# A change to a kernel

A Trainium2 kernel in raw Bass. Each change is traced through the code before it is run; then its result is given, and at the end why.

## The inputs

From the reference program:

~~~python
D_MODEL = 1024
BATCH = 1
SEQ = 128
DEPTH = 2
DEC_BATCH = 1
DEC_SEQ = 512
PAST_LEN = 128
GRID_W = 64
H_A = 4
D_A = 64
H_B = 4
D_B = 128
CONV_K = 5
CHUNK = 64
H_C = 4
D_C = 128
WIN_R = 8
WIN_C = 16
N_EXPERTS = 16
D_EXPERT = 1024
EC_FACTOR = 2
Q_BLOCK = 128
ROPE_BASE = 10000.0
EPS = 1e-6
NEG = -1e30
W_A = H_A * 2 * D_A
W_B = H_B * D_B
W_C = H_C * D_C
SPLIT_SIZES = (W_A, W_A, W_A,
               W_B, W_B, W_B, W_B,
               2 * H_B, 2 * H_B,
               W_C, W_C, W_C,
               D_MODEL, D_MODEL, D_MODEL)
D_IN = 3 * W_A + 4 * W_B + 4 * H_B + 3 * W_C + 3 * D_MODEL
kernel_name = 'hybrid_diffusion_prefix_trunk_step'
_drawn_inputs = setup_inputs
def setup_inputs(seed: int = 0) -> dict:
    key = jax.random.key(seed)
    keys = iter(jax.random.split(key, 40))
    def nrm(shape, scale):
        return jax.random.normal(next(keys), shape, jnp.float32) * scale
    D = D_MODEL
    dt = jnp.exp(jax.random.uniform(next(keys), (DEPTH, 2, H_B), jnp.float32, math.log(1e-3), math.log(1e-1)))
    return {
        'x_prompt': nrm((BATCH, SEQ, D), 1.0),
        'x_sample': nrm((DEC_BATCH, DEC_SEQ, D), 1.0),
        'c': nrm((DEC_BATCH, D), 1.0),
        'cache_diff_k': nrm((DEC_BATCH, DEPTH, PAST_LEN, H_A, 2 * D_A), 1.0),
        'cache_diff_v': nrm((DEC_BATCH, DEPTH, PAST_LEN, H_A, 2 * D_A), 1.0),
        'cache_na_k': nrm((DEC_BATCH, DEPTH, PAST_LEN, H_C, D_C), 1.0),
        'cache_na_v': nrm((DEC_BATCH, DEPTH, PAST_LEN, H_C, D_C), 1.0),
        'state_delta': nrm((DEC_BATCH, DEPTH, 2, H_B, D_B, D_B), 0.1),
        'c_ctx': nrm((D,), 1.0),
        'w_ada': nrm((DEPTH, D, 6 * D), 0.5 * D ** -0.5),
        'b_ada': nrm((DEPTH, 6 * D), 0.02),
        'g_norm1': 1.0 + nrm((DEPTH, D), 0.02),
        'g_norm2': 1.0 + nrm((DEPTH, D), 0.02),
        'w_in': nrm((DEPTH, D, D_IN), D ** -0.5),
        'conv_w': nrm((DEPTH, CONV_K, 3 * W_B), CONV_K ** -0.5),
        'a_log': jnp.log(jax.random.uniform(next(keys), (DEPTH, 2, H_B), jnp.float32, 1.0, 16.0)),
        'dt_bias': jnp.log(jnp.expm1(dt)),
        'g_onorm': 1.0 + nrm((DEPTH, D_B), 0.02),
        'lam_qk': nrm((DEPTH, 4, D_A), 0.1),
        'g_subln': 1.0 + nrm((DEPTH, 2 * D_A), 0.02),
        'rpb': nrm((DEPTH, H_C, 2 * WIN_R - 1, 2 * WIN_C - 1), 0.1),
        'w_br_a': nrm((DEPTH, W_A, D), W_A ** -0.5),
        'w_br_b': nrm((DEPTH, W_B, D), W_B ** -0.5),
        'w_br_c': nrm((DEPTH, W_C, D), W_C ** -0.5),
        'w_out': nrm((DEPTH, D, D), D ** -0.5),
        'w_router': nrm((DEPTH, D, N_EXPERTS), D ** -0.5),
        'w_e_gate': nrm((DEPTH, N_EXPERTS, D, D_EXPERT), D ** -0.5),
        'w_e_up': nrm((DEPTH, N_EXPERTS, D, D_EXPERT), D ** -0.5),
        'w_e_down': nrm((DEPTH, N_EXPERTS, D_EXPERT, D), D_EXPERT ** -0.5),
        'g_final': 1.0 + nrm((D,), 0.02),
    }
def setup_inputs(seed=0):
    import zlib
    import numpy as np
    out = dict(_drawn_inputs(seed))
    spreads = {}
    factors = {'cache_na_k': 3.719,
     'cache_na_v': 3.182,
     'state_delta': 3.342,
     'g_norm2': 6.615,
     'g_onorm': 8.0,
     'g_subln': 8.0,
     'rpb': 64.0,
     'g_final': 8.555}
    for name, (base, spread) in spreads.items():
        noise = np.random.default_rng([zlib.crc32(name.encode()), seed]).standard_normal(out[name].shape)
        drawn = base * np.exp(spread * noise) if base else spread * noise
        out[name] = __import__('jax').numpy.asarray(drawn.astype(out[name].dtype))
    for name, factor in factors.items():
        out[name] = (out[name] * factor).astype(out[name].dtype)
    return out
~~~

## The kernel

This version passes the check below. Parts that the changes do not touch are left out, as marked.

~~~python
import math
from contextlib import ExitStack
import numpy as np
import concourse.bass as bass
from concourse import mybir
F32 = mybir.dt.float32
U32 = mybir.dt.uint32
ALU = mybir.AluOpType
ACT = mybir.ActivationFunctionType
AX = mybir.AxisListType.X
P = 128
D = 1024
KD = D // P
DEPTH = 2
TS, TP = 512, 128
T = TS + TP
NT = T // P
NTS = TS // P
H = 4
# ... lines 20 to 27 left out
GRID_W = 64
# ... lines 29 to 41 left out
BRANCHES = "bca"
# ... lines 43 to 74 left out
FIRST_UNITS = KD + 2
SIDE_SLOTS = [(_e, _w) for _e in range(1, NE + 1) for _w in "dm"]
PASSES = [range(0, 4), range(4, 6), range(6, 8)]
# ... lines 78 to 86 left out
XADDS = 10 + len(PASSES) * KD + 2
def side_at(slot):
    return [w for s, w in SIDE if s == slot]
def side_before(e):
    return sum(1 for s, w in SIDE if s != "rest" and s[0] < e)
assert PRE_CHUNKS % RING == 0 and NMOE % RING == 0
# ... lines 93 to 98 stand in the diff
def chunk_used(c):
    l, q = c // LAYER_CHUNKS, c % LAYER_CHUNKS
    if q < PRE_CHUNKS:
# ... lines 102 to 108 left out
for _n, _w in [("ident", P), ("tri", 2 * P), ("strict", 2 * P), ("blk16", P), ("m32", P), ("m64", P), ("m128", P),
               ("negm", GRID_W), ("cos", TS), ("sin", TS), ("eps", 1), ("fold", 2), ("iota", T)]:
# ... lines 111 to 113 left out
def constants():
# ... lines 115 to 125 left out
    col = np.arange(P)[:, None] % GRID_W
# ... lines 127 to 160 left out
    at, left, out = iter(fill_units()), 0, {}
# ... lines 162 to 181 left out
    out, at = {}, 0
# ... lines 183 to 192 left out
GROUPS = [(0, 0), (1, 3), (0, 1), (1, 2), (0, 2), (1, 1), (0, 3), (1, 0), (0, 4), (1, 4)]
NG = len(GROUPS)
ADDS = [g in ((0, 2), (1, 1), (0, 3), (1, 0), (1, 4)) for g in GROUPS]
# ... lines 196 to 202 stand in the diff
        self.nc, self.ctx = nc, ctx
    def __missing__(self, name):
# ... lines 205 to 217 left out
def build(nc, A, O):
    with ExitStack() as ctx:
        sig = Signals(nc, ctx)
        def sb(name, words):
            return ctx.enter_context(nc.sbuf_tensor(name, [P, words], F32))
        xT = sb("xT", KD * T)[:, :].rearrange("p (k t) -> p k t", k=KD)
# ... lines 224 to 239 left out
        arena = sb("arena", 26880)
# ... lines 241 to 243 left out
        ident = C("ident")
        def at(off, shape):
            n = int(np.prod(shape))
            v = arena[:, off:off + n]
            if len(shape) == 2:
                v = v.rearrange("p (a b) -> p a b", a=shape[0])
            if len(shape) == 3:
                v = v.rearrange("p (a b c) -> p a b c", a=shape[0], b=shape[1])
            return v
# ... lines 253 to 261 left out
        xflat = xT.rearrange("p k t -> p (k t)")
        stage = [xflat[:, 512 * i:512 * i + 512] for i in range(NSTAGE)]
        adarow = [at(7680, (512,)), xflat[:, 512 * NSTAGE:512 * NSTAGE + 512]]
# ... lines 265 to 268 left out
        K = [at(10240, (H, T)), xflat[:, H * T:2 * H * T].rearrange("p (h t) -> p h t", h=H)]
# ... lines 270 to 274 left out
        combx = [at(21504 + 512 * i, (NTS, P)) for i in range(2)]
# ... lines 276 to 278 left out
        rot = xflat[:, 512 * (NSTAGE + 1):512 * (NSTAGE + 1) + TS]
        osq = at(26624, (P,))
# ... lines 281 to 287 stand in the diff
        picked = [at(22528 + D * i, (D,)) for i in range(NROWS)]
        h2tok = at(15872, (NT, D))
# ... lines 290 to 301 left out
        xtok = at(0, (NT, D))
        crow = at(5120, (P,))
        ytok = at(0, (2, D))
        ps = [ctx.enter_context(nc.psum_tensor(f"unit{i}", [P, 512], F32)) for i in range(2)]
        W = [ctx.enter_context(nc.psum_tensor(f"work{i}", [P, 512], F32)) for i in range(6)]
# ... lines 307 to 309 left out
        xspill = nc.dram_tensor("x_spill", [DEPTH, P, KD * T], F32).ap()
        RPW = 2 * GRID_W - 1
        rpt = vrow[0:H * (2 * WIN_R - 1), 0:RPW]
        def h4(ap):
            return ap[:, :].rearrange("p (h c) -> p h c", h=H)
        def tile_t(t):
            return slice(t * P, (t + 1) * P)
# ... lines 317 to 332 left out
        def _(sp):
            def slot_free(c):
                if c >= RING:
                    name, value = chunk_used(c - RING)
                    sp.wait_ge(sig[name], value)
            def load(c, src, words=4096, n=512):
                slot_free(c)
                sp.dma_start(ring[:, c % RING, 0:words].rearrange("p (k n) -> p k n", n=n), src)\
                    .then_inc(sig[f"chunk{c % RING}_loaded"], 16)
            for l in range(DEPTH):
# ... lines 343 to 355 left out
                def store_plan(q):
# ... lines 357 to 360 left out
                    for j in range(5):
                        n = stage_no(name, i, j)
                        if (name, j) in ROTATED:
                            sp.wait_ge(sig["rotated"], len(ROTATED) * l + ROTATED.index((name, j)) + 1)
                        else:
                            sp.wait_ge(sig["unit_emptied"], unit_no(l, name, i, j) + 1)
# ... lines 367 to 375 left out
                def spilled(name, i=0):
                    last = stage_no(name, i, 4)
                    for d in range(NSTAGE):
                        n = (last - d + NSTAGE) // NSTAGE
                        sp.wait_ge(sig[f"stage{d}_stored"], 16 * (l * STAGED[d] + n))
                def back(dst, name, i, done):
                    sp.dma_start(dst, spill[l, (SPILLED + LATE).index((name, i))]).then_inc(sig[done], 16)
                def store_late(i):
                    to = spill[l, len(SPILLED) + i].rearrange("p (h t) -> p h t", h=H)
                    for j in range(5):
                        sp.wait_ge(sig["late_emptied"], 5 * (2 * l + i) + j + 1)
                        src, dst = lstage[i][j], to[:, j - 1, 0:TS] if j else to[:, :, TS:T]
                        sp.dma_start(dst, src if j else src.rearrange("p (h t) -> p h t", h=H))\
                            .then_inc(sig["late_stored"], 16)
                def flat(x):
                    return x.rearrange("p a b -> p (a b)")
                for q in range(8):
                    load_plan(q)
                sp.wait_ge(sig["h_scaled"], (2 * l + 1) * KD)
                sp.dma_start(xspill[l], xflat).then_inc(sig["x_moved"], 16)
# ... lines 396 to 399 left out
                sp.wait_ge(sig["state_updated"], NG * (l + 1))
                spilled("ka")
                back(flat(K[0]), "ka", 0, "k_loaded")
                back(flat(Q[0]), "qa", 0, "q_loaded")
                back(flat(aV), "va", 0, "v_loaded")
                load_plan(last + 3)
                store_plan(last)
                sp.wait_ge(sig["v_loaded"], 16 * (2 * l + 1))
                sp.dma_start(O["new_diff_v"][0, l].rearrange("t h d -> t (h d)"), aV[:, NTS, :])\
                    .then_inc(sig["new_v_stored"], 16)
                spilled(*SPILLED[-1])
                sp.wait_ge(sig["mod_ready"], 12 * (l + 1))
                back(flat(K[1]), "kc", 0, "k_loaded")
                sp.wait_ge(sig["delta_turned"], H * (l + 1))
                back(flat(Q[1]), "qc", 0, "q_loaded")
                store_late(0)
                load_plan(last + 4)
                sp.wait_ge(sig["attn_out"], NPV * (2 * l + 1))
                sp.wait_ge(sig["new_v_stored"], 16 * (2 * l + 1))
                back(flat(aV), "vc", 0, "v_loaded")
# ... lines 420 to 438 stand in the diff
                    w = A[dict(g="w_e_gate", u="w_e_up", d="w_e_down")[part[0]]][l, e].rearrange("(k p) n -> p k n", p=P)
                    half = int(part[1])
                    load(l * LAYER_CHUNKS + PRE_CHUNKS + q, w[:, 4 * half:4 * half + 4, :], n=D)
        @block.gpsimd
        def _(pool):
# ... lines 444 to 448 left out
            for l in range(DEPTH):
# ... lines 450 to 469 left out
                if l:
                    pool.wait_ge(sig["x_added"], l * XADDS)
# ... lines 472 to 485 left out
                for i, (kk, vv) in enumerate((("cache_diff_k", "cache_diff_v"), ("cache_na_k", "cache_na_v"))):
                    if i:
                        pool.wait_ge(sig["state_stored"], 32 * (l + 1))
                    pool.dma_start(ctok[i], A[kk][0, l]).then_inc(sig[f"cache{i}_loaded"], 16)
                    pool.dma_start(cval[i], A[vv][0, l]).then_inc(sig[f"cache{i}_loaded"], 16)
                pool.wait_ge(sig["rpb_padded"], 16 * (l + 1))
                for h in range(H):
# ... lines 493 to 495 left out
                    if h >= 2:
                        pool.wait_ge(sig["bias_used"], NTS * (l * H + h - 1))
                    off = (l * H + h) * (2 * WIN_R - 1) * GRID_W * RPW + GRID_W - 1
                    src = bass.AP(scr.tensor, off, [[RPW - 1, GRID_W], [GRID_W * RPW, 2 * WIN_R - 1], [1, GRID_W]])
                    for rr in range(2):
                        pool.dma_start(b[rr * GRID_W:(rr + 1) * GRID_W, rr:rr + 2 * WIN_R - 1, :], src)\
                            .then_inc(sig[f"bias{h % 2}_loaded"], 16)
                    pool.wait_ge(sig[f"bias{h % 2}_loaded"], 32 * (l * H // 2 + h // 2 + 1))
# ... lines 504 to 508 left out
                for e in range(NE):
                    if e >= NROWS:
                        pool.wait_ge(sig["rows_turned"], l * NE + e - NROWS + 1)
                    pool.indirect_dma_start(picked[e % NROWS][0:SL, :], None, h2rows[l],
                                            bass.IndirectOffsetOnAxis(token[:, e:e + 1], 0))\
                        .then_inc(sig[f"rows{e % NROWS}_loaded"], 16)
        @block.tensor
        def _(pe):
            mm = nc.tensor.matmul
            tr = nc.tensor.transpose
            unit = [0]
            def begin(n):
                if n >= 2:
                    pe.wait_ge(sig["unit_emptied"], n - 1)
                return ps[n % 2]
# ... lines 524 to 526 left out
            def used(ins):
                ins.then_inc(sig["unit_computed"], 1)
            def project(l, name, i, src, kk=KD, wait=None):
                c = chunk_no(l, name, i)
                w = chunk_in(c)
                bank = begin(unit_no(l, name, i))
# ... lines 533 to 539 left out
                for m in range(4):
                    bank = begin(unit_no(l, name, i, 1 + m))
# ... lines 542 to 545 left out
            def ada(l, a):
                w = chunk_in(chunk_no(l, "ada", a))
                big = begin(unit_no(l, "ada", a))
# ... lines 549 to 556 left out
            def fold(l, a):
                pe.wait_ge(sig["unit_emptied"], unit_no(l, "ada", a, 1))
                if l or a:
                    pe.wait_ge(sig["mod_ready"], 12 * l + a)
                for m in range(4):
                    last = mm(W[5][:, 2 * m:2 * m + 2], adarow[a >= 4][:, tile_t(m)], C("fold"), start=True, stop=True)
                last.then_inc(sig["ada_folded"], 1)
                yield
# ... lines 565 to 568 left out
            def modulate(l, a):
                for _ in ada(l, a):
                    pass
                if a:
                    for _ in fold(l, a - 1):
                        pass
            def fill_rows(l, name, i):
                w = chunk_in(chunk_no(l, name, i))
                bank = begin(unit_no(l, name, i))
# ... lines 578 to 585 left out
                for m in range(4):
                    bank = begin(unit_no(l, name, i, 1 + m))
# ... lines 588 to 593 left out
            def fill_tokens(l, name, i):
                w = chunk_in(chunk_no(l, name, i))
                for t in range(NT):
                    big = begin(unit_no(l, name, i, t))
# ... lines 598 to 620 left out
            def filler(l):
                for name, i in FILL:
                    if name == "ada":
                        yield from ada(l, i)
                    elif name == "fold":
                        yield from fold(l, i)
                    elif kind_of(name) == "tm":
# ... lines 628 to 630 left out
            def norm_sum(n, k):
                pe.wait_ge(sig["squared"], n * KD + k + 1)
                mm(W[0][:, :], ones[:, :], sqb[:, k % 2, 0:TS], start=k == 0, stop=k == KD - 1)
# ... lines 634 to 663 stand in the diff
                def fill(gap):
                    for _ in range(GAPS[gap]):
                        next(fills, None)
# ... lines 667 to 810 left out
                for br in range(2):
# ... lines 812 to 827 left out
                    def scores(i):
# ... lines 829 to 838 left out
                        else:
# ... lines 840 to 846 left out
                            if br == 0:
                                mm(s[1][:, :], q[1], k[1], start=True, stop=True)
                                pe.wait_ge(sig["ctx_scored"], H * NTS * l + i)
# ... lines 850 to 865 left out
                    def weigh(h):
# ... lines 867 to 873 left out
                        else:
                            pe.wait_ge(sig["probs_copied"], NA * nb + 1 + NTS * (h + 1))
# ... lines 876 to 899 left out
                def sub_sums():
# ... lines 901 to 904 left out
                    last.then_inc(sig["sub_summed"], 1)
                for s in BRANCHES:
                    for half in range(2):
                        if s == "a" and half == 0:
                            pe.wait_ge(sig["sub_scaled"], H * (l + 1))
# ... lines 910 to 916 stand in the diff
                    for m in range(4):
                        for k in range(KD):
# ... lines 919 to 924 stand in the diff
                            last = mm(bank[:, :], w[:, k, m * P:(m + 1) * P], merged[:, k, 0:TS],
                                      start=k == 0, stop=k == KD - 1)
                        used(last)
                        if half or m:
                            norm_sum(2 * l + 1, 4 * half + m - 1)
                norm_sum(2 * l + 1, KD - 1)
# ... lines 931 to 936 left out
                for t in range(NT):
                    last = tr(W[0][:, NE * t:NE * t + NE], affT[0:NE, tile_t(t)], ident[0:NE, 0:NE])
                last.then_inc(sig["logits_computed"], 1)
                pe.wait_ge(sig["aff_ready"], l + 1)
                for t in range(NTS):
                    tr(W[3][0:NE, tile_t(t)], aff[:, t, :], ident)
                tr(W[4][0:NE, 0:TP], aff[:, NTS, :], ident).then_inc(sig["aff_turned"], 1)
# ... lines 944 to 952 left out
                tr(W[0][0:SL, 0:NE], slot[0:NE, 0:SL], ident[0:NE, 0:NE]).then_inc(sig["slot_turned"], 1)
# ... lines 954 to 963 left out
                def turn_rows(e):
                    b = e % NROWS
                    pe.wait_ge(sig[f"rows{b}_loaded"], 16 * (l * len(range(b, NE, NROWS)) + e // NROWS + 1))
# ... lines 967 to 983 left out
                def side_free(n):
                    if n:
                        pe.wait_ge(sig["x_added"], XADDS * l + 10 + n)
                def expert_chunk(e, part):
# ... lines 988 to 991 left out
                    big, low = dict(g=(ps[0], W[3]), u=(ps[1], W[4]), d=(W[2], W[5]))[kind]
# ... lines 993 to 1059 left out
                for k in range(KD):
                    if k >= 1:
                        pe.wait_ge(sig["x_added"], XADDS * (l + 1) - KD + k - 1)
# ... lines 1063 to 1071 left out
            pe.wait_ge(sig["h_scaled"], (2 * DEPTH + 1) * KD)
# ... lines 1073 to 1081 left out
        def _(act):
            a_ = nc.scalar.activation
            ch = Chain(act, sig["act_chain"])
            eps = C("eps")
            act.dma_start(xtok[:, 0:NTS, :], A["x_sample"][0].rearrange("(t p) d -> p t d", p=P))\
                .then_inc(sig["x_loaded"], 16)
            act.dma_start(xtok[:, NTS, :], A["x_prompt"][0]).then_inc(sig["x_loaded"], 16)
# ... lines 1089 to 1091 left out
            def emptied(ins):
                ins.then_inc(sig["unit_emptied"], 1)
            def copy_context(n, dst, f=ACT.Copy):
                emptied(a_(dst, h4(unit(n)), f))
            def copy_unit(n, dst, f=ACT.Copy):
                emptied(a_(dst, unit(n)[:, :], f))
            def ada(l, a):
                n = unit_no(l, "ada", a)
                big = unit(n)
                emptied(a_(adarow[a >= 4], big[:, :], ACT.Copy))
            def fold(l, a):
                act.wait_ge(sig["ada_folded"], 12 * l + a + 1)
                a_(mod[:, 4 * a:4 * a + 4, :], W[5][:, 0:8].rearrange("p (m g) -> p m g", g=2), ACT.Copy)\
                    .then_inc(sig["mod_ready"], 1)
            def square(n, k):
                if k >= 2:
                    act.wait_ge(sig["square_summed"], n * KD + k - 1)
                a_(sqb[:, k % 2, :], xT[:, k, :], ACT.Square).then_inc(sig["squared"], 1)
            def root(n):
                act.wait_ge(sig["square_summed"], (n + 1) * KD)
                act.wait_ge(sig["consts_loaded"], 16)
                a_(rt[:, 0, 0:TS], W[0][:, :], ACT.Sqrt, bias=eps, scale=1.0 / D)
# ... lines 1114 to 1129 stand in the diff
                ada(l, a)
            def shift(n, base):
                for k in range(KD):
                    act.wait_ge(sig["h_scaled"], n * KD + k + 1)
                    for g, cols in GRP:
                        last = a_(hT[:, k, cols], hT[:, k, cols], ACT.Identity, bias=mod[:, base + k, g:g + 1])
# ... lines 1136 to 1151 stand in the diff
                        if name == "fold":
                            fold(l, i)
                            continue
                        if name == "ada":
                            act.wait_ge(sig["x_moved"], 16 * (2 * l + 1))
                            ada(l, i)
                            continue
                        n = stage_no(name, i, j)
                        if n < NSTAGE:
                            act.wait_ge(sig["x_moved"], 16 * (2 * l + 1))
                        else:
                            act.wait_ge(sig[f"stage{n % NSTAGE}_stored"], 16 * (l * STAGED[n % NSTAGE] + n // NSTAGE))
                        copy_unit(unit_no(l, name, i, j), stage[n % NSTAGE])
# ... lines 1165 to 1186 left out
                a_(gt2_, gt2_, ACT.Ln, bias=1.0).then_inc(sig["dt_log"], 1)
# ... lines 1188 to 1209 left out
                a_(rt[:, 1, TS:T], W[3][:, 0:TP], ACT.Sqrt, bias=eps).then_inc(sig["qk_rooted"], 1)
# ... lines 1211 to 1224 left out
                for i, (d, t) in enumerate(GROUPS):
                    n = NG * l + i
                    act.wait_ge(sig["gdiff_ready"], n + 1)
                    a_(gE, gE, ACT.Exp, scale=-1.0).then_inc(sig["decay_ready"], 1)
# ... lines 1229 to 1235 left out
                    a_(gLT, h4(W[0]), ACT.Copy).then_inc(sig["lt_ready"], 1)
# ... lines 1237 to 1239 left out
                    a_(gD2, h4(W[1]), ACT.Copy).then_inc(sig["powers_copied"], 1)
                    drain((i, 2))
                    act.wait_ge(sig["powers_computed"], 3 * n + 2)
                    a_(gD4, h4(W[1]), ACT.Copy).then_inc(sig["powers_copied"], 1)
                    drain((i, 3))
                    act.wait_ge(sig["powers_computed"], 3 * n + 3)
                    a_(gD2T, h4(W[1]), ACT.Copy).then_inc(sig["powers_copied"], 1)
# ... lines 1247 to 1249 left out
                    a_(gD, h4(W[1]), ACT.Copy).then_inc(sig["s0_ready"], 1)
                    drain((i, 6))
                    for s in range(3):
                        act.wait_ge(sig["merge_computed"], 2 * (3 * n + s) + 1)
                        a_(gD2, h4(W[2]), ACT.Copy).then_inc(sig["y_ready"], 1)
# ... lines 1255 to 1257 left out
                    a_(gDT, h4(W[1]), ACT.Copy, scale=-1.0).then_inc(sig["w_ready"], 1)
                    drain((i, 13))
                    act.wait_ge(sig["vnew_computed"], n + 1)
                    a_(gD4, h4(W[0]), ACT.Copy).then_inc(sig["vnew_ready"], 1)
# ... lines 1262 to 1265 left out
                a_(orms, orms, ACT.Sqrt, bias=eps, scale=1.0 / P).then_inc(sig["o_rooted"], 1)
                for d in range(2):
                    act.wait_ge(sig["state_updated"], NG * (l + 1))
                    act.dma_start(O["new_state_delta"][0, l, d].rearrange("h k v -> k h v"), state[2 + d])\
                        .then_inc(sig["state_stored"], 16)
                drain(("o", 4))
# ... lines 1272 to 1279 stand in the diff
                    nb = 2 * l + br
                    act.wait_ge(sig["keys_turned"], nb + 1)
                    a_(ckT, h4(W[3]), ACT.Copy)
# ... lines 1283 to 1288 left out
                    def exps(i):
# ... lines 1290 to 1295 left out
                        if h < 0:
                            for g in range(H):
                                for c in range(2 - br):
                                    j = 2 * g + c
                                    last = a_(prob[p][:, c, tile_t(g)], s[c][:, tile_t(g)], ACT.Exp,
                                              bias=nmp[:, j:j + 1], scale=0.125 if br == 0 else P ** -0.5,
                                              accum_out=rsp[:, j:j + 1])
                        elif br == 0:
                            for c in range(2):
                                a_(prob[p][:, c, 0:TS], s[c][:, :], ACT.Exp, bias=nm[p][:, c:c + 1], scale=0.125,
                                   accum_out=rs[p][:, c:c + 1])
                                last = a_(prob[p][:, c, TS:T], s[2][:, tile_t(c)], ACT.Exp, bias=nm[p][:, c:c + 1],
                                          scale=0.125, accum_out=rs[p][:, 2 + c:3 + c])
# ... lines 1309 to 1312 left out
                    def copy_probs(i):
                        h, qt = AUNITS[i]
                        act.wait_ge(sig["probs_turned"], NA * nb + i + 1)
                        if h < 0:
                            a_(aT[:, NTS, :], ps[0][:, :], ACT.Copy).then_inc(sig["probs_copied"], 1)
# ... lines 1318 to 1320 left out
                        a_(aT[:, 0:NTS, tile_t(qt)], h4(ps[0]), ACT.Copy).then_inc(sig["probs_copied"], 1)
                        if qt == NTS - 1:
                            act.wait_ge(sig["ctx_turned"], H * nb + h + 1)
                            a_(aT[:, NTS, :], ps[1][:, :], ACT.Copy).then_inc(sig["ctx_copied"], 1)
                    def copy_out(h):
                        act.wait_ge(sig["pv_computed"], NPV * nb + h + 2)
                        out = oaT if br == 0 else ocT
                        if h < 0:
                            a_(out[:, :, TS:T], h4(ps[1]), ACT.Copy).then_inc(sig["attn_out"], 1)
                        else:
                            a_(out[:, h, 0:TS], ps[1][:, :], ACT.Copy).then_inc(sig["attn_out"], 1)
                    def copy_late(j):
                        act.wait_ge(sig["late_computed"], 5 * nb + j + 1)
                        a_(lstage[br][j], ps[1][:, :], ACT.Copy).then_inc(sig["late_emptied"], 1)
                    exps(0)
                    exps(1)
                    if br:
                        act.wait_ge(sig["late_stored"], 16 * (5 * nb))
# ... lines 1339 to 1341 left out
                    for i in range(NA):
                        if i == 0:
                            copy_late(0)
                        if i and AUNITS[i - 1][1] >= NTS - 1:
# ... lines 1346 to 1356 left out
                for h in range(H):
                    a_(sq1[:, h, :], oaT[:, h, :], ACT.Square).then_inc(sig["sub_squared"], 1)
# ... lines 1359 to 1378 stand in the diff
                    if half:
                        act.wait_ge(sig["x_added"], v)
                    bank = unit(n)
                    for k in range(4):
                        last = a_(xtmpp[:, k, :], bank[:, tile_t(k)], ACT.Copy,
                                  scale=mod[:, gbase + 4 * half + k, 1:2])
                    emptied(last)
                    for k in range(4):
                        emptied(a_(xtmp[:, k % 2, :], unit(n + 1 + k)[:, :], ACT.Copy,
                                   scale=mod[:, gbase + 4 * half + k, 0:1]))
                        act.wait_ge(sig["x_added"], v + 2 + k)
                        square(2 * l + 1, 4 * half + k)
                for half in range(2):
                    gate_units("wo", half, 0, half, XADDS * l + 5 * half, 16)
                root(2 * l + 1)
                shift(2 * l + 1, 24)
                a_(stat[:, 95:96], eps, ACT.Exp)
# ... lines 1396 to 1446 left out
            for n in range(2 * NT):
# ... lines 1448 to 1452 left out
                if half:
                    act.wait_ge(sig["y_copied"], n + 1)
                    dst = O["y_sample"][0, tile_t(t), :] if t < NTS else O["y_prompt"][0]
# ... lines 1456 to 1458 left out
            act.wait_ge(sig["new_k_stored"], 32 * DEPTH)
            act.wait_ge(sig["new_v_stored"], 32 * DEPTH)
            act.wait_ge(sig["state_stored"], 32 * DEPTH)
            act.wait_ge(sig["rpb_padded"], 16 * DEPTH)
        @block.vector
        def _(dve):
            v_ = nc.vector
            ch = Chain(dve, sig["vec_chain"])
            TT, TSC, STT = v_.tensor_tensor, v_.tensor_scalar, v_.scalar_tensor_tensor
            def cols4(x, w=P):
# ... lines 1469 to 1477 stand in the diff
                    last.then_inc(sig["h_scaled"], 1)
            def keep_vectors(l):
# ... lines 1480 to 1490 stand in the diff
                ch.link(TT(mod[:, 0:16, :], mod[:, 0:16, :],
                           vcol[:, 0:16].unsqueeze(2).to_broadcast([P, 16, 2]), ALU.add))
                ch.link(STT(amod[:, 0], mod[:, 8:16, :], 1.0, vcol[:, V_G1:V_G1 + 8].unsqueeze(2).to_broadcast([P, KD, 2]),
                            ALU.add, ALU.mult))
                norm_scale(2 * l, lambda k, g: amod[:, 0, k, g:g + 1])
# ... lines 1496 to 1502 left out
                for i, s in enumerate(("qb", "kb", "vb")):
                    for h in range(H):
                        m = H * i + h
                        dve.wait_ge(sig["unit_emptied"], unit_no(l, s, 0, 1 + h) + 1)
# ... lines 1507 to 1540 left out
                def rotate(hook):
                    for (name, j), part in ROTATIONS[hook]:
                        n = len(ROTATED) * l + ROTATED.index((name, j))
                        x = stage[stage_no(name, 0, j) % NSTAGE]
                        if part == 0:
                            dve.wait_ge(sig["unit_emptied"], unit_no(l, name, 0, j) + 1)
# ... lines 1547 to 1646 left out
                for br in range(2):
# ... lines 1648 to 1658 left out
                    def maxima(i):
# ... lines 1660 to 1663 left out
                        if h < 0:
# ... lines 1665 to 1668 left out
                            scale = -0.125 if br == 0 else -P ** -0.5
# ... lines 1670 to 1734 left out
                def scale_sub(h):
                    if h == 0:
                        dve.wait_ge(sig["sub_rooted"], l + 1)
                        ch.link(TSC(vcol[:, V_GS:V_GS + 1], vcol[:, V_GS:V_GS + 1], 1.0 - lam0, None, ALU.mult))
                    ch.link(v_.reciprocal(rt1[:, h, :], rt1[:, h, :]))
                    STT(oaT[:, h, :], oaT[:, h, :], vcol[:, V_GS:V_GS + 1], rt1[:, h, :], ALU.mult, ALU.mult)\
                        .then_inc(sig["sub_scaled"], 1)
                dve.wait_ge(sig["late_stored"], 160 * (l + 1))
                for b in range(3):
                    for half in range(2):
                        def merge(dst, gate, prod):
                            if b == 0:
                                TT(dst, gate, prod, ALU.mult).then_inc(sig["merged_ready"], 1)
                            else:
                                ch.link(TT(prod, gate, prod, ALU.mult))
                                TT(dst, dst, prod, ALU.add).then_inc(sig["merged_ready"], 1)
# ... lines 1751 to 1760 stand in the diff
                    dve.wait_ge(sig["unit_emptied"], n + 1)
                    x = xT[:, 4 * half:4 * half + 4, :]
                    TT(x[:, :, TS:T], x[:, :, TS:T], xtmpp, ALU.add).then_inc(sig["x_added"], 1)
                    for k in range(4):
                        dve.wait_ge(sig["unit_emptied"], n + 2 + k)
                        TT(x[:, k, 0:TS], x[:, k, 0:TS], xtmp[:, k % 2, :], ALU.add).then_inc(sig["x_added"], 1)
                dve.wait_ge(sig["x_moved"], 16 * (2 * l + 2))
                for half in range(2):
# ... lines 1769 to 1774 stand in the diff
                ch.mark(v_.memset(best[0:NE, SL:SL + 16], 0.0))
                ch.link(v_.memset(slot[0:NE, SL:SL + 16], 0.0))
# ... lines 1777 to 1829 left out
                def add_scattered(n, bank, k):
                    dve.wait_ge(sig["scatter_computed"], (XADDS - 10) * l + n + 1)
                    if n >= KD:
                        dve.wait_ge(sig["x_added"], XADDS * l + 10 + (n - KD if n < 2 * KD else KD + k) + 1)
                    x = xT[:, k, 0:TS]
                    STT(x, bank[:, :], mod[:, 40 + k, 0:1], x, ALU.mult, ALU.add).then_inc(sig["x_added"], 1)
# ... lines 1836 to 1846 left out
                if l + 1 < DEPTH:
                    keep_vectors(l + 1)
                for half in range(2):
                    dve.wait_ge(sig["scatter_computed"], (XADDS - 10) * l + 2 * KD + half + 1)
                    for k in range(4):
                        x = xT[:, 4 * half + k, TS:T]
                        last = STT(x, W[3 + half][:, tile_t(k)], mod[:, 40 + 4 * half + k, 1:2], x, ALU.mult, ALU.add)
                    last.then_inc(sig["x_added"], 1)
# ... lines 1855 to 1860 stand in the diff
         ("new_na_v", (1, DEPTH, TP, H, P)), ("new_state_delta", (1, DEPTH, 2, H, P, P))]
def kernel(**inputs):
# ... lines 1863 to 1875 left out
~~~

## The check

Each version is built for the chip and then run in the instruction-level simulator with its race detector on. The run must end, and the outputs must be finite and agree with the reference within bounds. A version can fail by a data race, a semaphore race, a deadlock, NaN or inf, wrong values, a read of memory that it has not written, or a refusal by the build. The simulator fills memory that was never written with NaN and refuses most reads of bytes that still belong to an earlier tile.

## Change 1, to the kernel above

~~~diff
--- before.py
+++ after.py
@@ -93,6 +93,8 @@
 def moe_no(l, e, part):
     return l * NMOE + MOE_AT[e, part]
 def unit_no(l, name, i=0, j=0):
+    if l == 0 and name == "ada" and i < 4:
+        return i if i < 3 else 3 + FIRST_UNITS
     return FIRST_UNITS + l * LAYER_UNITS + UNIT_AT[name, i] + j
 def chunk_no(l, name, i=0):
     return l * LAYER_CHUNKS + CHUNK_AT[name, i]
@@ -196,7 +198,7 @@
 AUNITS = [(-1, NTS)] + [(h, qt) for h in range(H) for qt in range(NTS)]
 NA = len(AUNITS)
 NPV = 1 + H
-SUB_AT = [(0, 1, 0), (0, 1, 2), (1, 0, 0), (1, 0, 2)]
+SUB_AT = [(0, 1, 2), (1, 0, 0), (1, 0, 2), (1, 1, 0)]
 class Signals(dict):
     def __init__(self, nc, ctx):
         super().__init__()
@@ -281,7 +283,7 @@
         sq1, rt1 = at(19968, (H, T)), at(22528, (H, T))
         merged = at(7680, (KD, T))
         lstage = [[xflat[:, 512 * j:512 * j + 512] for j in range(5)], [at(10240 + 512 * j, (512,)) for j in range(5)]]
-        gsig = [at(12800, (4, T)), at(17408, (4, T))]
+        gsig = [xflat[:, 0:4 * T].rearrange("p (k t) -> p k t", k=4)] + [at((17408, 12800)[i % 2], (4, T)) for i in range(5)]
         brs, brsp = at(15360, (2, TS)), at(16384, (H, TP))
         xtmp, xtmpp = at(0, (2, TS)), at(2 * TS, (H, TP))
         XE = [at(20992 + KD * (SLS + SLOTP) * i, (KD, SLS + SLOTP)) for i in range(2)]
@@ -420,19 +422,21 @@
                 sp.wait_ge(sig["v_loaded"], 16 * (2 * l + 2))
                 sp.dma_start(O["new_na_v"][0, l].rearrange("t h d -> t (h d)"), aV[:, NTS, :])\
                     .then_inc(sig["new_v_stored"], 16)
+                sp.wait_ge(sig["late_stored"], 80 * (2 * l + 1))
+                back(flat(gsig[0]), "g" + BRANCHES[0], 0, "gate0_loaded")
                 store_late(1)
                 load_plan(last + 5)
                 sp.wait_ge(sig["attn_out"], NPV * (2 * l + 2))
                 sp.wait_ge(sig["new_v_stored"], 16 * (2 * l + 2))
-                for g in range(2):
-                    back(flat(gsig[g]), "g" + BRANCHES[0], g, f"gate{g}_loaded")
-                sp.dma_start(xflat, xspill[l]).then_inc(sig["x_moved"], 16)
+                back(flat(gsig[1]), "g" + BRANCHES[0], 1, "gate1_loaded")
                 for g in range(2, 6):
                     load_plan(last + 4 + g)
                     sp.wait_ge(sig["merged_ready"], 5 * (6 * l + g - 1))
                     if g == 2:
                         sp.wait_ge(sig["late_stored"], 160 * (l + 1))
-                    back(flat(gsig[g % 2]), "g" + BRANCHES[g // 2], g % 2, f"gate{g % 2}_loaded")
+                    back(flat(gsig[g]), "g" + BRANCHES[g // 2], g % 2, f"gate{g % 2}_loaded")
+                    if g == 2:
+                        sp.dma_start(xflat, xspill[l]).then_inc(sig["x_moved"], 16)
                 for q in range(last + 10, PRE_CHUNKS):
                     load_plan(q)
                 for q, (e, part) in enumerate(MOE):
@@ -634,30 +638,32 @@
                 mm(W[1][:, 0:TP], ones[:, :], sqb[:, k % 2, TS:T], start=k == 0, stop=k == KD - 1)\
                     .then_inc(sig["square_summed"], 1)
             pe.wait_ge(sig["consts_loaded"], 16)
-            pe.wait_ge(sig["x_loaded"], 32)
-            for k in range(KD):
-                big = begin(k)
-                for t in range(NTS):
-                    last = tr(big[:, tile_t(t)], xtok[:, t, tile_t(k)], ident)
-                used(last)
-            for half in range(2):
-                big = begin(KD + half)
-                for k in range(4):
-                    last = tr(big[:, tile_t(k)], xtok[:, NTS, tile_t(4 * half + k)], ident)
-                used(last)
             pe.wait_ge(sig["cond_silu"], 1)
             pe.wait_ge(sig["cond_loaded"], 48)
             tr(W[0][:, 0:24], crow[0:24, :], ident[0:24, 0:24]).then_inc(sig["cond_turned"], 1)
             pe.wait_ge(sig["cond_ready"], 1)
+            for a in range(3):
+                modulate(0, a)
+            pe.wait_ge(sig["x_loaded"], 32)
+            for half in range(2):
+                big = begin(3 + half)
+                for k in range(4):
+                    last = tr(big[:, tile_t(k)], xtok[:, NTS, tile_t(4 * half + k)], ident)
+                used(last)
+            for k in range(KD):
+                big = begin(5 + k)
+                for t in range(NTS):
+                    last = tr(big[:, tile_t(t)], xtok[:, t, tile_t(k)], ident)
+                used(last)
+                if k:
+                    norm_sum(0, k - 1)
+            norm_sum(0, KD - 1)
             for l in range(DEPTH):
                 if l == 0:
                     turn_vectors(0)
-                    for a in range(4):
-                        modulate(0, a)
+                    modulate(0, 3)
                     for _ in fold(0, 3):
                         pass
-                    for k in range(KD):
-                        norm_sum(0, k)
                 for i, s in enumerate(("qb", "kb", "vb", "zb")):
                     project(l, s, 0, hT, wait=(lambda k: (sig["h_ready"], 2 * l * KD + k + 1)) if i == 0 else None)
                 fills = filler(l)
@@ -910,7 +916,7 @@
                         project(l, "br" + s, half, dict(a=oaT, b=obT, c=ocT)[s], kk=H)
                         if s == BRANCHES[0] and half == 0:
                             sub_sums()
-                pe.wait_ge(sig["merged_ready"], 30 * (l + 1))
+                pe.wait_ge(sig["merged_ready"], 30 * l + 26)
                 for half in range(2):
                     w = chunk_in(chunk_no(l, "wo", half))
                     bank = begin(unit_no(l, "wo", half))
@@ -919,6 +925,7 @@
                             last = mm(bank[:, tile_t(m)], w[:, k, m * P:(m + 1) * P], merged[:, k, TS:T],
                                       start=k == 0, stop=k == KD - 1)
                     used(last)
+                    pe.wait_ge(sig["merged_ready"], 30 * (l + 1))
                     for m in range(4):
                         bank = begin(unit_no(l, "wo", half, 1 + m))
                         for k in range(KD):
@@ -1114,16 +1121,13 @@
                 a_(rt[:, 0, TS:T], W[1][:, 0:TP], ACT.Sqrt, bias=eps, scale=1.0 / D).then_inc(sig["rooted"], 1)
             def norm(l):
                 for k in range(KD):
-                    if l:
-                        act.wait_ge(sig["x_added"], XADDS * l - KD + k + 1)
-                    elif k == 0:
-                        act.wait_ge(sig["unit_emptied"], FIRST_UNITS)
+                    act.wait_ge(sig["x_added"], XADDS * l - KD + k + 1)
                     square(2 * l, k)
-                    if l and k % 2 and l < DEPTH:
+                    if k % 2 and l < DEPTH:
                         modulate(l, k // 2)
-                if l and l < DEPTH:
+                root(2 * l)
+                if l < DEPTH:
                     fold(l, 3)
-                root(2 * l)
             def modulate(l, a):
                 if a:
                     fold(l, a - 1)
@@ -1136,16 +1140,18 @@
                     last.then_inc(sig["h_ready"], 1)
             act.wait_ge(sig["cond_loaded"], 48)
             a_(crow[0:16, :], crow[0:16, :], ACT.Silu).then_inc(sig["cond_silu"], 1)
+            for a in range(3):
+                modulate(0, a)
+            for half in range(2):
+                copy_context(3 + half, xT[:, 4 * half:4 * half + 4, TS:T])
             for k in range(KD):
-                copy_unit(k, xT[:, k, 0:TS])
-            for half in range(2):
-                copy_context(KD + half, xT[:, 4 * half:4 * half + 4, TS:T])
+                copy_unit(5 + k, xT[:, k, 0:TS])
+                act.wait_ge(sig["unit_emptied"], 6 + k)
+                square(0, k)
+            root(0)
+            modulate(0, 3)
+            fold(0, 3)
             for l in range(DEPTH):
-                if l == 0:
-                    for a in range(4):
-                        modulate(0, a)
-                    fold(0, 3)
-                    norm(0)
                 shift(2 * l, 0)
                 def drain(gap):
                     for name, i, j in DRAINS[gap]:
@@ -1272,8 +1278,6 @@
                 for h in range(H):
                     drain(("o", h))
                 drain("rest")
-                act.wait_ge(sig["delta_turned"], H * (l + 1))
-                act.wait_ge(sig["state_stored"], 32 * (l + 1))
                 act.wait_ge(sig["lam_dots"], l + 1)
                 a_(lam4[:, 2:4], lam4[:, 0:2], ACT.Exp).then_inc(sig["lam_exp"], 1)
                 for br in range(2):
@@ -1359,20 +1363,21 @@
                 for b, s in enumerate(BRANCHES):
                     for half in range(2):
                         g = 2 * b + half
-                        act.wait_ge(sig[f"gate{half}_loaded"], 16 * (3 * l + b + 1))
-                        a_(gsig[half], gsig[half], ACT.Sigmoid).then_inc(sig["gate_ready"], 1)
                         if g:
                             act.wait_ge(sig["merged_ready"], 5 * (6 * l + g - 1) + 1)
                         copy_context(unit_no(l, "br" + s, half), brsp)
+                        act.wait_ge(sig[f"gate{half}_loaded"], 16 * (3 * l + b + 1))
+                        a_(gsig[g], gsig[g], ACT.Sigmoid).then_inc(sig["gate_ready"], 1)
                         for m in range(4):
                             if g or m >= 2:
                                 act.wait_ge(sig["merged_ready"], 5 * (6 * l + g) + (m if m >= 2 else m - 1))
                             copy_unit(unit_no(l, "br" + s, half, 1 + m), brs[:, m % 2, :])
-                        if g == 0:
-                            act.wait_ge(sig["sub_summed"], l + 1)
-                            for h in range(H):
-                                a_(rt1[:, h, 0:TS], W[h][:, :], ACT.Sqrt, bias=eps, scale=1.0 / P)
-                            a_(rt1[:, :, TS:T], h4(W[4]), ACT.Sqrt, bias=eps, scale=1.0 / P).then_inc(sig["sub_rooted"], 1)
+                            if g == 1 and m == 1:
+                                act.wait_ge(sig["sub_summed"], l + 1)
+                                for h in range(H):
+                                    a_(rt1[:, h, 0:TS], W[h][:, :], ACT.Sqrt, bias=eps, scale=1.0 / P)
+                                a_(rt1[:, :, TS:T], h4(W[4]), ACT.Sqrt, bias=eps, scale=1.0 / P)\
+                                    .then_inc(sig["sub_rooted"], 1)
                 act.wait_ge(sig["mod2_ready"], l + 1)
                 def gate_units(name, i, j, half, v, gbase):
                     n = unit_no(l, name, i, j)
@@ -1469,9 +1474,10 @@
                 return x.unsqueeze(2).to_broadcast([P, H, w])
             def heads(m):
                 return m.unsqueeze(1).to_broadcast([P, H, P])
-            def norm_scale(n, col):
+            def norm_root(n):
                 dve.wait_ge(sig["rooted"], n + 1)
                 ch.link(v_.reciprocal(rt[:, 0, :], rt[:, 0, :]))
+            def norm_scale(n, col):
                 for k in range(KD):
                     for g, cols in GRP:
                         last = STT(hT[:, k, cols], xT[:, k, cols], col(k, g), rt[:, 0, cols], ALU.mult, ALU.mult)
@@ -1480,11 +1486,14 @@
                 dve.wait_ge(sig["vectors_turned"], l + 1)
                 ch.link(v_.tensor_copy(vcol[:, :], W[0 if l else 2][:, 0:V_ROWS]))
             v_.memset(ones[:, :], 1.0)
+            for bank in ps:
+                v_.memset(bank[:, :], 0.0)
             dve.wait_ge(sig["cond_turned"], 1)
             v_.tensor_copy(ccol[:, :], W[0][:, 0:24]).then_inc(sig["cond_ready"], 1)
             dve.wait_ge(sig["consts_loaded"], 16)
             for l in range(DEPTH):
                 lam0 = 0.8 - 0.6 * math.exp(-0.3 * l)
+                norm_root(2 * l)
                 if l == 0:
                     keep_vectors(0)
                 dve.wait_ge(sig["mod_ready"], 12 * l + 4)
@@ -1751,10 +1760,10 @@
                         n = unit_no(l, "br" + BRANCHES[b], half)
                         dve.wait_ge(sig["gate_ready"], 6 * l + 2 * b + half + 1)
                         dve.wait_ge(sig["unit_emptied"], n + 1)
-                        merge(merged[:, 4 * half:4 * half + 4, TS:T], gsig[half][:, :, TS:T], brsp)
+                        merge(merged[:, 4 * half:4 * half + 4, TS:T], gsig[2 * b + half][:, :, TS:T], brsp)
                         for m in range(4):
                             dve.wait_ge(sig["unit_emptied"], n + 2 + m)
-                            merge(merged[:, 4 * half + m, 0:TS], gsig[half][:, m, 0:TS], brs[:, m % 2, :])
+                            merge(merged[:, 4 * half + m, 0:TS], gsig[2 * b + half][:, m, 0:TS], brs[:, m % 2, :])
                             if (b, half, m) in SUB_AT:
                                 scale_sub(SUB_AT.index((b, half, m)))
                 def add_x(n, half):
@@ -1769,6 +1778,7 @@
                     add_x(unit_no(l, "wo", half), half)
                 dve.wait_ge(sig["mod2_ready"], l + 1)
                 dve.wait_ge(sig["x_added"], XADDS * l + 10)
+                norm_root(2 * l + 1)
                 norm_scale(2 * l + 1, lambda k, g: amod[:, 1, k, g:g + 1])
                 for b in range(2):
                     ch.mark(v_.memset(picked[b][SLS:SLS + SLOTP, :], 0.0))
@@ -1855,6 +1865,7 @@
                 for k in range(KD):
                     add_scattered(2 * KD + 2 + k, W[2 + 2 * (k % 2)], k)
                 dve.wait_ge(sig["x_added"], XADDS * (l + 1))
+            norm_root(2 * DEPTH)
             norm_scale(2 * DEPTH, lambda k, g: ccol[:, 16 + k:17 + k])
 _OUTS = [("y_prompt", (1, TP, D)), ("y_sample", (1, TS, D)), ("new_diff_k", (1, DEPTH, TP, H, P)),
          ("new_diff_v", (1, DEPTH, TP, H, P)), ("new_na_k", (1, DEPTH, TP, H, P)),
~~~

### Trace

1. Hunks in order.
- `unit_no`: layer 0 `ada` 0..3 get units 0, 1, 2, 13 (`FIRST_UNITS = KD + 2 = 10`). The early return does not use `j`.
- `SUB_AT`: the four `scale_sub` calls sit later, the last at (1,1,0).
- `gsig`: six views. Index 0 is `xflat[0:2560]`; indices 1, 3, 5 are arena 17408; indices 2, 4 are arena 12800.
- SP: gate 0 is loaded early after `late_stored`; the `xspill` reload moves behind the g == 2 load.
- PE start: `modulate(0, 0..2)` first, then context units 3, 4, then x units 5..12 with `norm_sum(0, ...)`, then `modulate(0, 3)`.
- PE `wo`: waits `merged_ready` 30l+26 before the context part and 30(l+1) before the rest.
- ACT `norm`: the layer 0 case goes, and `root` precedes `fold(l, 3)`.
- ACT start: mirrors the PE order.
- ACT before attention: waits on `delta_turned` and `state_stored` go.
- ACT gates: `brsp` is copied before the sigmoid; the `rt1` roots move to g == 1, m == 1.
- DVE: `norm_root` split off; memset of both `ps` banks; merges index `gsig[2 * b + half]`.

2. Unit numbering. The order on PE is ada 0,1,2 in units 0,1,2; context in 3,4; x in 5..12; ada 3 in 13. ACT drains 0,1,2, then `3 + half`, then `5 + k`, then 13. All fourteen numbers are used once and in order. `begin(n)` waits `unit_emptied >= n - 1`, so each reuse of a `ps` bank follows its emptying. The sequence itself closes.

3. Does any caller of `unit_no` pass `j` for layer 0 `ada`? `fold` on PE does: `pe.wait_ge(sig["unit_emptied"], unit_no(l, "ada", a, 1))`. For other layers this yields unit number + 1, meaning the unit has been emptied. With the new return, `j` is dropped:
- fold(0,0): waits 0, while emptying of unit 0 raises the count to 1.
- fold(0,1): waits 1, needs 2.
- fold(0,2): waits 2, needs 3.
- fold(0,3): waits 13, needs 14.
Each wait is one short.

4. Does something else order these reads? `fold` reads `adarow[a >= 4]`, that is `adarow[0]`, arena 7680..8192. The writer is ACT `emptied(a_(adarow[a >= 4], big[:, :], ACT.Copy))`.
- PE `modulate(0,0)`: only ada 0. `modulate(0,1)`: ada 1 in unit 1, where `begin(1)` has no wait since n < 2; then fold(0,0) with a threshold of 0. The line `if l or a` also skips `mod_ready`. In the printed lines PE has waited on nothing that follows ACT's copy of unit 0.
- PE `modulate(0,2)`: `begin(2)` waits `unit_emptied >= 1`, which covers unit 0 only. fold(0,1) then waits 1, and `mod_ready >= 12*0 + 1`. ACT's order is ada 0, fold 0, ada 1, fold 1, so `mod_ready` = 1 comes before the copy of unit 1. The matmul read of `adarow[0]` and ACT's write of row 1 are unordered.
- fold(0,2) comes after `begin(12)`, which waits 11, so unit 2 is emptied. This one closes.
- fold(0,3): `begin(13)` waits 12 and the fold waits 13. Count 13 is the emptying of unit 12, so the copy of unit 13 is not covered. `mod_ready >= 3` is reached by fold 2, which ACT runs before ada 3. It is open as well.
The middle of PE `ada` is left out. Its visible duties are the chunk and the bank; a chunk load comes from SP and says nothing about ACT's copy.

5. Which symptom shows? Ada 1's matmuls and possibly its chunk load stand between unit 0's completion and fold(0,0), so the copy may well have landed in time. The order is still missing. Fold(0,1) follows the ada 2 matmuls in the same manner. If the copy were late, fold(0,0) would see unwritten or partial data, but the unordered pair exists on every schedule.

6. The `ps` memsets: ACT copies all 128 partitions of unit 0, which earlier transposes used to fill. DVE clears both banks before the `tensor_copy` that increments `cond_ready`, and PE waits for that before ada 0. DVE is a strict FIFO and the memset is fp32, legal in PSUM. Nothing suspicious beyond the reliance on that later increment.

7. Gate 0 early: `gsig[0]` shares `xflat[0:2560]` with `lstage[0]`. `late_stored >= 80 * (2l + 1)` is 80 for layer 0 and 240 for layer 1, exactly the five stores of branch 0 on top of 160 per layer. `K[1]` is `xflat[2560:5120]` and does not meet it. The reload of x waits `merged_ready >= 5 * (6l + 1)`, after the g = 0 merges have read gate 0, and `attn_out` for K. Both close.

8. Gates 2..5: gate 2 goes to 12800..15360, above `lstage[1]`, which ends at 12800, and below `brs` at 15360. Gate 3 reuses 17408 after 10 merges, gate 4 reuses 12800 after 15. Each follows the last reader.

9. `merged_ready` 30l+26: g = 5 counts from 25, and its first merge is the context one, giving 26. All context columns are done by then. `scale_sub` at (0,1,2) needs `sub_rooted`, which ACT raises after its m = 1 copy and before m = 2, so no cycle. Branch a needs four scalings, the last at (1,1,0) within branch c; PE's wait stands at branch a. No deadlock.

10. `norm_root` waits `rooted >= n + 1`, and ACT now roots before `fold(l, 3)`. At layer 0, `root(0)` needs `square_summed` = 8, which PE delivers before `modulate(0, 3)`; no loop. The removed `state_stored` wait is matched in part by Pool's own wait before cache 1; users of the other regions lie in omitted lines.

11. Weighing: the dropped `j` leaves fold(0,0), fold(0,1) and fold(0,3) reading `adarow[0]` with no order against ACT's write. It comes at the very start and is certain to be unordered. NaN or wrong values from a late copy are only possible. The forecast is a data race on the SBUF row, reported at the first folds.

Verdict before the run: it fails with a data race (chance of passing: 4 in 100).

### Result

The version failed with a data race.

~~~text
RaceCondition: Single-core race (core 0)
WRITE(arena) without proper synchronization with prior op READ(arena) which is PE instruction #18, but this WRITE is only synchronized with PE instructions through #9.
Prior Instruction I-1173 :  PE Matmult wait:S[unit_emptied]>=0 out=[dt.float32@work5_set:[[512, 128], [1, 2]]] in=[dt.float32@cst_set+2241:[[2243, 128], [1, 2]], dt.float32@arena_set+7680:[[26880, 128], [1, 128]]] start_tensor_calc=True stop_tensor_calc=True tile_size=(128, 128) tile_position=(0, 0) 
Current Instruction I-14716 : ACT Activation wait:S[unit_computed]>=1 out=[dt.float32@arena_set+7680:[[26880, 128], [1, 512]]] in=[dt.float32@unit0_set:[[512, 128], [1, 512]], 0, 1, 0] func=ActivationFunctionType.Copy  update:S[unit_emptied]++1
~~~

## Trying a fix

Steps 3 and 4 found it: PE Matmult #18 is fold(0,0), waiting `unit_emptied` >= 0 and reading arena+7680, while ACT's copy, synchronized with PE through #9, writes that row. The early return in `unit_no` must add `j`, which mends all four folds together.

~~~diff
--- before.py
+++ after.py
@@ -95,5 +95,5 @@
 def unit_no(l, name, i=0, j=0):
     if l == 0 and name == "ada" and i < 4:
-        return i if i < 3 else 3 + FIRST_UNITS
+        return (i if i < 3 else 3 + FIRST_UNITS) + j
     return FIRST_UNITS + l * LAYER_UNITS + UNIT_AT[name, i] + j
 def chunk_no(l, name, i=0):
~~~

The folds of layer 0 now wait for 1, 2, 3 and 14 emptied units, each count raised by the very copy that fills the row. ACT runs every such copy before it waits on `ada_folded`, so no cycle arises. Calls with j = 0 keep their numbers. What remains is a fault hidden by the early stop, above all around the early gate 0 load or the waits dropped before attention, whose other users lie in left-out lines. Chance of passing: 80 in 100.

The patched version passed the check.

The run confirms that the added `j` gives layer 0's folds the missing order and that no second fault shows in the simulator; the patched version was not run on a chip. The patch cures the fault and gives up no part of the change. "mends all four folds together" goes too far: fold(0,2) was already ordered by `begin(13)`, as its wait for 12 covers unit 2. The early gate 0 load passed, but no run tested it alone.

## Why change 1 failed

The deciding rule comes from the code and the message: another engine's read must be ordered after the write whose data it takes, as by a wait on the writer's count or on that of a later compute instruction of the writer's engine, and `fold` relies on the 1 it passes as `j` for that. Before the change the call fell through to the general return, which adds `j`. The Trainium skill's architecture overview says that engines run in parallel and synchronize only through semaphores, so a chip could fold an unwritten or partly written row; not run on one.

The trace in hindsight. The forecast was right, and step 3 decided it by evaluating `unit_no` for the caller that passes `j`.

Step 5 guessed that "the copy may well have landed in time"; the message settles this, placing the read before the write. Step 4 noted that the middle of PE `ada` is left out; the message shows that nothing there gave the order. The open waits of fold(0,1) and fold(0,3) recount as in the trace, though the message names only one read. Step 10 left the dropped `state_stored` wait to omitted lines; the patched version drops it as well and ran clean in the simulator.

To carry over. When a numbering helper gains an early return for special cases, evaluate it for every caller and argument, above all for waits that use an offset such as `j` = 1 to mean that the unit's copy is complete.
